# A change to a kernel

A Trainium2 kernel in raw Bass. Each change is traced through the code before it is run; then its result is given, and at the end why.

## The inputs

From the reference program:

~~~python
D_MODEL = 1024
BATCH = 1
SEQ = 256
DEPTH = 1
HEAD_DIM = 128
HEADS_PER_GROUP = 4
ATTN_GROUPS = ((128, 1), (512, 4), (2048, 16))
N_ATTN_GROUPS = len(ATTN_GROUPS)
ATTN_HEADS = HEADS_PER_GROUP * N_ATTN_GROUPS
ATTN_QK_WIDTH = ATTN_HEADS * HEAD_DIM
ATTN_OUT_WIDTH = HEADS_PER_GROUP * HEAD_DIM
BLOCK = 128
ROPE_THETA = 500000.0
ROPE_DIM = HEAD_DIM // 4
SSM_WIDTH = 512
SSM_GROUP = 16
SSM_GROUPS = SSM_WIDTH // SSM_GROUP
SSM_STATE = 64
DT_MIN = 0.001
DT_MAX = 0.1
D_FF = -(-8 * D_MODEL // (3 * 256)) * 256
PLE_DIM = 256
EPS = 1e-6
IN_WIDTH = 3 * ATTN_QK_WIDTH + SSM_WIDTH + 2 * D_MODEL
DEPTH_2 = 2
GRID_W = 64
CTX_LEN = 256
N_MIXERS = 4
Q_BLOCK = 128
ROPE_THETA_2 = 10000.0
NORM_EPS = 1e-6
CONV_WIDTH = 31
CONV_PAD = CONV_WIDTH // 2
GQA_HEADS = 16
GQA_KV_HEADS = 4
GQA_GROUP = GQA_HEADS // GQA_KV_HEADS
GQA_HEAD_DIM = D_MODEL // GQA_HEADS
POOL_WINDOWS = (2, 4, 8, 16)
POOL_GROUP = D_MODEL // len(POOL_WINDOWS)
MLA_HEADS = 16
MLA_NOPE = 64
MLA_V = 64
def setup_inputs(seed=0):
    out = dict(first_inputs(seed))
    for name, value in second_inputs(seed + 1).items():
        if name != "x":
            out[name + "_2"] = value
    return out
def setup_inputs(seed=0):
    import zlib
    import numpy as np
    out = dict(_drawn_inputs(seed))
    spreads = {}
    factors = {'g_mix': 3.822,
     'a_re': 8.0,
     'a_im': 3.353,
     'log_dt': 3.443,
     'b_re': 4.783,
     'b_im': 4.719,
     'c_re': 4.659,
     'c_im': 4.687,
     'ctx_2': 4.027,
     'norm1_g_2': 5.177,
     'conv_b_dw_2': 8.0,
     'conv_ln_g_2': 5.015,
     'conv_ln_b_2': 8.0,
     'gqa_q_norm_2': 8.0,
     'gqa_k_norm_2': 8.0}
    for name, (base, spread) in spreads.items():
        noise = np.random.default_rng([zlib.crc32(name.encode()), seed]).standard_normal(out[name].shape)
        drawn = base * np.exp(spread * noise) if base else spread * noise
        out[name] = __import__('jax').numpy.asarray(drawn.astype(out[name].dtype))
    for name, factor in factors.items():
        out[name] = (out[name] * factor).astype(out[name].dtype)
    return out
~~~

## The kernel

This version passes the check below. Parts that the changes do not touch are left out, as marked.

~~~python
from contextlib import ExitStack
import numpy as np
import concourse.bass as bass
from concourse import mybir
ALU = mybir.AluOpType
ACT = mybir.ActivationFunctionType
F32 = mybir.dt.float32
F32R = mybir.dt.float32r
I32 = mybir.dt.int32
AX_X = mybir.AxisListType.X
P = 128
TR = 8
D = 1024
KD = D // P
T1 = 256
HD = 128
NHG = 4
# ... lines 18 to 36 left out
PHASES = [("in", 28), ("attnproj", 2), ("glu", 4), ("out", 4), ("ffn", 22), ("down", 11), ("ple", 5),
          ("pw1", 8), ("pw2", 4), ("ff1a", 16), ("ff2a", 16), ("qkv", 6), ("wo", 4), ("ff1b", 16), ("ff2b", 16)]
FIRST = {}
_b = 0
for _name, _n in PHASES:
    FIRST[_name] = _b
# ... lines 43 to 46 left out
MODS = 48
HALVES = 48
class Pos:
    def __init__(self, b, l, i=0):
        self.b, self.l, self.q, self.k, self.h = b + 4 * i, l + 4 * i, b // 4 + i, b % 4, l // 2 + 2 * i
        self.least = l
def each_block(eng, phase, body, roll=True):
    b0, n = FIRST[phase], COUNT[phase]
    l = 0
    while l < n:
        if roll and l >= 4 and (b0 + l) % 4 == 0 and n - l >= 8:
            quads = (n - l - 1) // 4
            with eng.Fori(0, quads) as i:
                for k in range(4):
                    body(Pos(b0 + l + k, l + k, i))
            l += 4 * quads
# ... lines 63 to 76 stand in the diff
CW = sum(w for _, w in CONSTS)
def program(nc, I, out):
    ctx = ExitStack()
    with ctx:
        def sb(name, shape, dt=F32):
            return ctx.enter_context(nc.sbuf_tensor(name, shape, dt))
        def sem(name):
            return ctx.enter_context(nc.semaphore(name))
# ... lines 85 to 89 left out
        X = sb("X", [P, 2, KD, T1])
        cst = sb("cst", [P, CW])
        C = {}
# ... lines 93 to 97 left out
        rstd = sb("rstd", [P, 512])
# ... lines 99 to 101 left out
        scc = sb("scc", [P, 46])
        stat = sb("stat", [P, 64])
        A = sb("A", [P, 22016])
        def area(start, n):
            return A[:, start:start + n]
# ... lines 107 to 143 left out
        hid1 = area(0, DFF // P * T1)
        sg1 = area(6144, 1024).rearrange("p (r w) -> p r w", r=2)
        tg1 = area(7168, 1024).rearrange("p (r w) -> p r w", r=2)
        pin = area(8192, 512)
# ... lines 148 to 166 stand in the diff
        gtab = area(17408, 512).rearrange("p (s t) -> p s t", s=2)
        gt1 = area(4608, 1024).rearrange("p (r w) -> p r w", r=2)
# ... lines 169 to 172 left out
        pb = [ctx.enter_context(nc.psum_tensor(f"bank{n}", [P, 512], F32)) for n in range(8)]
        landed = [sem(f"raw_landed{n}") for n in range(RAW)]
        whi_ready = sem("whi_ready")
        wlo_ready = sem("wlo_ready")
        block_done = sem("block_done")
# ... lines 178 to 184 stand in the diff
        mod_ready = sem("mod_ready")
        x_landed = sem("x_landed")
        cst_landed = sem("cst_landed")
        ssm_landed = sem("ssm_landed")
        mask_landed = sem("mask_landed")
# ... lines 190 to 196 stand in the diff
        ctx_summed = sem("ctx_summed")
        ctx_std = sem("ctx_std")
# ... lines 199 to 204 left out
        nlo_ready = sem("nlo_ready")
        evac = {name: sem("evac_" + name) for name, _ in PHASES}
# ... lines 207 to 242 left out
        sig_ready = sem("sig_ready")
# ... lines 244 to 250 left out
        xlo_ready = sem("x_lo_ready")
        plep_ready = sem("plep_ready")
# ... lines 253 to 264 stand in the diff
        cen_ready = sem("centred_ready")
        vsq_ready = sem("var_sq_ready")
        vsum_done = sem("var_sum_done")
        lstd_ready = sem("ln_std_ready")
        lnx_ready = sem("ln_scaled_ready")
        lns_ready = sem("ln_silu_ready")
        lny_ready = sem("ln_silu_product_ready")
        lnhi_ready = sem("ln_hi_ready")
# ... lines 273 to 279 stand in the diff
        gq_n = sem("gq_normed")
        gq_rot = sem("gq_rotated")
# ... lines 282 to 321 left out
        def _(sync):
            def load(phase, p):
                if p.least >= 4 or FIRST[phase] >= 4:
                    sync.wait_ge(wlo_ready, p.b - 3)
                src = source(phase, p)
                dst = raw[:, p.k, :].rearrange("p (c m) -> p c m", c=src.shape[1])
                sync.dma_start(dst, src).then_inc(landed[p.k], 16)
            def load_mod(layer, t):
                ring_, landed_ = (modraw1, modraw1_landed) if layer else (modraw, modraw_landed)
                n = len(landed_)
# ... lines 332 to 339 stand in the diff
                    for l in range(28):
                        load(name, Pos(l, l))
                        if l == 1:
                            sync.dma_start(crw, I["ct"]).then_inc(ssm_landed, 16)
                            sync.dma_start(bl, I["bl"]).then_inc(ssm_landed, 16)
                        if 4 <= l:
                            load_mod(0, 2 * (l - 4))
                            load_mod(0, 2 * (l - 4) + 1)
                        if l == 4:
                            sync.dma_start(msk[:, 0:1152], I["masks"]).then_inc(mask_landed, 16)
                    continue
                if name == "out":
                    sync.wait_ge(s_used, TR)
                    sync.wait_ge(roped, 12)
                    sync.wait_ge(y_done, NTILE)
                    sync.dma_start(X[:, 1, :, :], I["ctx"]).then_inc(ctx_landed, 16)
# ... lines 356 to 376 stand in the diff
            sync.wait_ge(out_stored, 64)
        NU = [4, 4, 4, 8, 8, 8, 4]
# ... lines 379 to 382 left out
        SUM_BANK = [7, 0, 0, 2, 7, 7, 7]
# ... lines 384 to 401 left out
        def sums(pe, r):
            for u in range(NSQ[r]):
                pe.wait_ge(sq_ready, SQBASE[r] + u + 1)
                s = flat(SQ_AT[r], u)
                if NSQ[r] == 4:
                    mm = sum_pair(pe, pb[SUM_BANK[r]][:, 0:256], s, u)
                else:
                    mm = pe.matmul(pb[SUM_BANK[r]][:, :], C["ones"], s, start=(u == 0), stop=(u == 7))
                mm.then_inc(sq_used, 1)
        def std(act, r):
            w = 256 if NSQ[r] == 4 else 512
            act.wait_ge(sq_used, SQBASE[r + 1])
            act.activation(rstd[:, 0:w], pb[SUM_BANK[r]][:, 0:w], ACT.Sqrt, scale=1.0 / D, bias=epsb).then_inc(std_ready, 1)
        def hi_parts(act, r):
            for u in range(NU[r]):
                act.wait_ge(n_ready, NBASE[r] + u + 1)
                act.activation(ahi[:, 512 * u:512 * u + 512], flat(NB_AT[r], u), ACT.Copy).then_inc(nhi_ready, 1)
        def lo_parts(pool, r):
            for u in range(NU[r]):
                pool.wait_ge(nhi_ready, NBASE[r] - 4 * (r > 2) + u + 1)
                pool.tensor_tensor(alo[:, 512 * u:512 * u + 512], flat(NB_AT[r], u),
                                   ahi[:, 512 * u:512 * u + 512].bitcast(F32), ALU.subtract).then_inc(nlo_ready, 1)
        def wait_norm(pe, r, kc=None):
# ... lines 425 to 430 stand in the diff
        ROT_BANK = [0, 1, 0, 5, 4, 7]
        def units_of(l):
            return [e for e in range(6) if UNIT_BLOCK[e] == l]
        @block.scalar
        def _(act):
            chain = [0]
            def link(ins):
                chain[0] += 1
                ins.then_inc(ach, 1)
                act.wait_ge(ach, chain[0])
            def hi(p_b, q, k):
# ... lines 442 to 444 left out
                act.activation(whi[:, k % 2, :], raw[:, kk, :], ACT.Copy).then_inc(whi_ready, 1)
# ... lines 446 to 449 left out
            act.dma_start(cst[:, :], I["consts"]).then_inc(cst_landed, 16)
            act.dma_start(posw[:, 0, :].bitcast(I32), I["pos"]).then_inc(pos_landed, 16)
# ... lines 452 to 490 left out
            def attention_out(n):
                c0 = 2048 + 256 * (n // 2) + 128 * (n % 2)
                act.wait_ge(o_done, n + 1)
                act.activation(ahi[:, c0:c0 + 128], pb[6][:, 0:128], ACT.Copy).then_inc(ohi_ready, 1)
# ... lines 495 to 505 left out
            def yhi(c):
                act.wait_ge(gelu_ready, c + 1)
                act.activation(ahi[:, 3072 + 256 * c:3328 + 256 * c], u_s[:, c, :], ACT.Copy).then_inc(yhi_ready, 1)
            def mod_rows(layer, m):
                n = 6 * layer + m
# ... lines 511 to 518 stand in the diff
                    mod_rows(0, (l - 6) // 4)
                attention_early(l - GATE0)
                ahead(p)
                bank = pb[l % 2][:, :].rearrange("p (a t) -> p a t", a=2)
                act.wait_ge(block_done, p.b + 1)
                if l < Q0:
                    act.activation(u_s[:, 2 * l:2 * l + 2, :], bank, ACT.Copy).then_inc(evac["in"], 1)
                    if l == 1:
                        rotary_sines()
                elif l < K0:
                    act.activation(q_s[:, 2 * (l - Q0):2 * (l - Q0) + 2, :], bank, ACT.Copy).then_inc(evac["in"], 1)
                elif l < V0:
                    act.activation(k_s[:, 2 * (l - K0):2 * (l - K0) + 2, :], bank, ACT.Copy).then_inc(evac["in"], 1)
                elif l < GATE0:
                    if l == V0:
                        act.wait_ge(ct_ready, 1)
                    act.activation(v_s[:, :, 256 * (l - V0):256 * (l - V0) + 256], bank, ACT.Copy)\
                       .then_inc(evac["in"], 1)
# ... lines 537 to 615 left out
            for l in range(5):
# ... lines 617 to 623 left out
                else:
                    act.activation(area(8704 + 512 * (l - 1), 512), pb[3 + l][:, :], ACT.Sigmoid).then_inc(sig_ready, 1)
# ... lines 626 to 630 left out
            squares(act, 2, lambda u: [(evac["ple"], u + 1)])
            std(act, 2)
            last_ahead("ple")
            act.wait_ge(ctx_summed, 4)
            act.activation(rstd[:, 256:512], pb[1][:, 256:512], ACT.Sqrt, scale=1.0 / D, bias=epsb)\
# ... lines 636 to 674 stand in the diff
                    for m in range(2):
# ... lines 676 to 694 stand in the diff
                    act.wait_ge(vsum_done, u - 3)
# ... lines 696 to 702 stand in the diff
                   .then_inc(lns_ready, 1)
                if u >= 1:
                    v = u - 1
                    act.wait_ge(lny_ready, v + 1)
                    act.activation(ahi[:, 512 * v:512 * v + 512], cacc[:, v, :, :].rearrange("p s t -> p (s t)"),
                                   ACT.Copy).then_inc(lnhi_ready, 1)
            act.wait_ge(lny_ready, KD)
            act.activation(ahi[:, 512 * 7:4096], cacc[:, 7, :, :].rearrange("p s t -> p (s t)"),
                           ACT.Copy).then_inc(lnhi_ready, 1)
# ... lines 712 to 715 left out
            def relus(p):
# ... lines 717 to 719 left out
                for m in range(1 if one else 2):
                    if one:
                        n, w = p.l, 32 + p.l
                        par, src = (p.least % 2), pb[p.k]
                        first = p.least < 2
                    else:
                        n, w = p.l * 2 + m, p.l * 2 + m
                        par, src = m, pb[2 * p.k + m]
# ... lines 728 to 766 left out
            def head_std(e):
                n = UNITS[e]
                act.wait_ge(gq_ms, e + 1)
                act.activation(gsq[:, 512 * n:512 * n + 512], pb[MS_BANK[e]][:, :], ACT.Sqrt, scale=1.0 / 64,
                               bias=epsb).then_inc(gq_std, 1)
# ... lines 772 to 831 left out
        def _(dve):
            chain = [0]
            def link(ins):
                chain[0] += 1
                ins.then_inc(dch, 1)
                dve.wait_ge(dch, chain[0])
# ... lines 838 to 1126 left out
                    dve.tensor_tensor(xu, xu, s.rearrange("p (a t) -> p a t", a=2), ALU.add).then_inc(evac["ple"], 1)
# ... lines 1128 to 1133 left out
            def norm_mod(r, layer, shift, g):
# ... lines 1135 to 1138 left out
                for u in range(NU[r]):
                    nb = ring(NB_AT[r], u)
                    if u >= 4:
                        dve.wait_ge(nlo_ready, nb0 + u - 3)
# ... lines 1143 to 1147 left out
                    else:
                        link(dve.tensor_tensor(nb, X[:, 0, 2 * u:2 * u + 2, :],
                                               rstd[:, 0:256].unsqueeze(1).broadcast_to([P, 2, T1]), ALU.mult))
                        for a in range(2):
                            c = 2 * u + a
                            i = dve.tensor_scalar(nb[:, a, :], nb[:, a, :], amul[:, c, 0:1],
                                                  mods[:, layer, 8 * shift + c, 0:1], ALU.mult, ALU.add)
                    i.then_inc(n_ready, 1)
            last_ahead("ple")
            dve.wait_ge(ctx_std, 1)
# ... lines 1158 to 1195 stand in the diff
            dve.wait_ge(lstd_ready, 1)
            link(dve.reciprocal(rstd[:, :], rstd[:, :]))
            for u in range(KD):
                cu = cacc[:, u, :, :].rearrange("p s t -> p (s t)")
                link(dve.tensor_tensor(cu, cu, rstd[:, :], ALU.mult))
                dve.tensor_scalar(cu, cu, C["lng"][:, u:u + 1], C["lnb"][:, u:u + 1], ALU.mult, ALU.add)\
                   .then_inc(lnx_ready, 1)
                if u >= 1:
# ... lines 1204 to 1206 left out
                    dve.tensor_tensor(cv, cv, csq[:, v % 4, :], ALU.mult).then_inc(lny_ready, 1)
            cv = cacc[:, 7, :, :].rearrange("p s t -> p (s t)")
            dve.wait_ge(lns_ready, 8)
            dve.tensor_tensor(cv, cv, csq[:, 3, :], ALU.mult).then_inc(lny_ready, 1)
# ... lines 1211 to 1246 left out
            def head_rotate(e):
                n = UNITS[e]
                x = area(512 * n, 512)
                if n < 4:
                    part = x.rearrange("p (a t) -> p a t", a=2)
# ... lines 1252 to 1254 left out
                else:
                    part, rot = x[:, 0:256], pb[ROT_BANK[e]][:, 0:256]
# ... lines 1257 to 1320 left out
        def _(pool):
            chain = [0]
            def link(ins):
                chain[0] += 1
                ins.then_inc(pch, 1)
                pool.wait_ge(pch, chain[0])
# ... lines 1327 to 1382 left out
            for n in range(8):
                pool.wait_ge(evac["in"], GATE0 + n + 1)
# ... lines 1385 to 1394 left out
            hidden_lo(0, 0, 11, 512, hid1, 2048)
            pool.wait_ge(phi_ready, 1)
# ... lines 1397 to 1416 stand in the diff
                                   ahi[:, 512 * u:512 * u + 512].bitcast(F32), ALU.subtract).then_inc(lnlo_ready, 1)
            lo_parts(pool, 4)
# ... lines 1419 to 1442 left out
        def _(pe):
# ... lines 1444 to 1450 left out
            def feature_block(p, kn, outs, at, t, chunk_wait=None, free=False):
                pe.wait_ge(wlo_ready, p.b + 1)
                (wh, wl), w = tiles(p, kn)
                ms = range(w // P)
                for c, m in ([(c, m) for c in range(kn) for m in ms] if (chunk_wait or free) and t == 512 else
                             [(c, m) for m in ms for c in range(kn)]):
                    if chunk_wait and m == 0:
                        chunk_wait(c)
                    mm = three(outs(m), wh[:, c, P * m:P * m + P], wl[:, c, P * m:P * m + P],
                               ahi[:, at + t * c:at + t * c + t], alo[:, at + t * c:at + t * c + t],
                               c == 0, c == kn - 1)
                    if free and m == ms[-1] and c in (1, 3):
                        mm.then_inc(chunks_free, 1)
                mm.then_inc(block_done, 1)
            def token_block(p, t, na):
                pe.wait_ge(wlo_ready, p.b + 1)
                (wh, wl), _ = tiles(p, KD)
                for a in range(na):
                    for c in range(KD):
                        x0 = t * c + P * a
                        bank = pb[(p.l % 2 if na == 2 else 2 + a // 2)]
                        mm = three(bank[:, 256 * (a % 2):256 * (a % 2) + 256], ahi[:, x0:x0 + P], alo[:, x0:x0 + P],
                                   wh[:, c, :], wl[:, c, :], c == 0, c == KD - 1)
                mm.then_inc(block_done, 1)
            def row_block(p, at, t, last, bank0=0, tile_wait=None):
# ... lines 1476 to 1479 left out
                for c, m in ([(c, m) for m in range(8) for c in range(2)] if last else
# ... lines 1481 to 1484 left out
                    mm = three(o_, wh[:, c, P * m:P * m + P], wl[:, c, P * m:P * m + P],
                               ahi[:, s + t * c:s + t * c + t], alo[:, s + t * c:s + t * c + t],
                               p.least == 0 and c == 0 and m % per == 0, last and c == 1,
                               skip_group_check=True)
# ... lines 1489 to 1507 stand in the diff
                pick = C["ident"].rearrange("p (g w) -> p g w", g=4)[:, :, 0:2]
                for n in range(2):
                    x0 = 256 + 16 * m + 8 * n
                    mm = pe.matmul(pb[7][:, x0:x0 + 8], modrow[layer][:, m % 2, P * n:P * n + P], pick,
                                   start=True, stop=True)
                mm.then_inc(mod_turned, 1)
            pe.wait_ge(cst_landed, 16)
            sums(pe, 0)
            def ssm_bu(j):
                r = 32 * (j % 4)
                if j == 0:
                    pe.wait_ge(ssm_landed, 32)
                    pe.wait_ge(evac["in"], 2)
                if j >= 2:
                    pe.wait_ge(bu_used, j - 1)
                for s in range(2):
                    mm = pe.matmul(half(2 + 2 * (j % 2), s), bl[r:r + 32, j // 4, s, :], u_s[r:r + 32, j // 4, :],
                                   start=True, stop=True)
                mm.then_inc(bu_done, 1)
            def ssm_y(j):
# ... lines 1528 to 1533 left out
                for s in range(2):
                    mm = pe.matmul(pb[6][r:r + 32, 256 * (c % 2):256 * (c % 2) + 256], ct[:, s, j, :],
# ... lines 1536 to 1544 left out
            def scores(n):
# ... lines 1546 to 1550 left out
                for kt in range(1 + qt):
                    for g in range(NG):
                        mm = pe.matmul(pb[4 + kt][:, P * g:P * g + P], q_s[:, NHG * g + h, P * qt:P * qt + P],
                                       k_s[:, NHG * g + h, P * kt:P * kt + P], start=True, stop=True)
                mm.then_inc(s_done, 1)
            def turn_probs(n):
# ... lines 1557 to 1559 left out
                for kt in range(1 + n % 2):
                    for g in range(NG):
                        x0 = 384 * kt + P * g
                        mm = pe.transpose(pb[2 + kt][:, P * g:P * g + P], pr[:, n % 2, x0:x0 + P], C["ident"])
                mm.then_inc(pt_done, 1)
            def weigh(n):
# ... lines 1566 to 1572 left out
                for kt in range(1 + qt):
                    for g in range(NG):
                        mm = pe.matmul(pb[6][:, 0:128], v_s[:, kt, P * (NHG * g + h):P * (NHG * g + h) + P],
# ... lines 1576 to 1626 left out
            def pe_ffn(p):
                if p.least >= 4:
                    pe.wait_ge(evac["ffn"], 2 * p.h - 2)
                feature_block(p, KD, lambda m: half(p.k, m), 0, T1,
                              (lambda c: wait_norm(pe, 1, c)) if p.least == 0 else None)
# ... lines 1632 to 1636 left out
            for l in range(5):
# ... lines 1638 to 1640 left out
                else:
                    feature_block(p, KD, lambda m: half(3 + l, m), 0, T1,
# ... lines 1643 to 1647 left out
                        sum_pair(pe, pb[1][:, 256:512], flat(SQ_AT[3], u), u).then_inc(ctx_summed, 1)
# ... lines 1649 to 1660 stand in the diff
                    t = pieces.pop(0)
                    most -= 1
# ... lines 1663 to 1692 stand in the diff
                p = Pos(FIRST["pw2"] + l, l)
# ... lines 1694 to 1698 left out
                feature_block(p, KD, lambda m: pb[2 * p.k + m][:, :], 0, 512,
                              (lambda c: pe.wait_ge(lnlo_ready, c + 1)) if l == 0 else None)
            pe.wait_ge(evac["pw2"], 8)
            sums(pe, 4)
            def pe_ff1(p, one, r):
                if p.least >= 4:
                    pe.wait_ge(relu_ready, 32 + p.l - 3 if one else 2 * p.l - 6)
                feature_block(p, KD, (lambda m: half(p.k, m)) if one else (lambda m: pb[2 * p.k + m][:, :]), 0,
                              T1 if one else 512, (lambda c: wait_norm(pe, r, c)) if p.least == 0 else None,
                              not one and p.least == 15)
            each_block(pe, "ff1a", lambda p: pe_ff1(p, False, 4))
            def pe_ff2(p, name, n, at, t):
                pe.wait_ge(hlo_ready, n + 1 + p.l)
                row_block(p, at, t, p.least == COUNT[name] - 1, 0 if t == 512 else 4,
                          (lambda m: pe.wait_ge(relu_ready, 25 + m)) if t == 512 and p.least == 0 else None)
# ... lines 1714 to 1731 left out
            for l in range(7):
# ... lines 1733 to 1737 left out
                elif l < 6:
                    pe.wait_ge(wlo_ready, p.b + 1)
                    (wh, wl), _ = tiles(p, KD)
                    for m in range(2):
                        for c in range(KD):
                            mm = three(half(2 + l, m), wh[:, c, P * m:P * m + P], wl[:, c, P * m:P * m + P],
# ... lines 1744 to 1752 left out
            def gscores(h):
# ... lines 1754 to 1765 left out
                for qt in range(2):
                    mm = pe.matmul(pb[2 * (h % 2) + qt][:, :], qg[l0:l0 + 64, c, P * qt:P * qt + P],
# ... lines 1768 to 1830 left out
    return dict(ident=np.eye(P, dtype=f), ones=np.ones((P, P), f), halves=halves, rotg=rot, invf=invf), \
        gtab, np.concatenate(masks, axis=1)
def kernel(**a):
# ... lines 1834 to 1841 left out
        return np.concatenate([chunked(v[0]), chunked(v[1])], axis=1)
    parts = dict(own)
    parts.update(
        gmix=chunked(a["g_mix"][0]), gffn=chunked(a["g_ffn"][0]), gfinal=chunked(a["g_final"]),
        convb=chunked(a["conv_b_dw_2"][0]), lng=chunked(a["conv_ln_g_2"][0]), lnb=chunked(a["conv_ln_b_2"][0]),
# ... lines 1847 to 1858 left out
    for part, (b, c) in enumerate(((a["b_re"], a["c_re"]), (a["b_im"], a["c_im"]))):
        b4 = b[0].reshape(4, 4, 2, 64, 16)
        c4 = c[0].reshape(NTILE, 2, 16, 64)
        for g in range(2):
            bl[:, :, g, :, part, g, :] = b4[:, :, g].transpose(1, 0, 3, 2)
            ct[g, :, part, :, g, :] = c4[:, g].transpose(2, 0, 1)
    bl = np.ascontiguousarray(bl.transpose(0, 2, 3, 1, 4, 5, 6)).reshape(P, 1024)
    ct = ct.reshape(P, 1024)
# ... lines 1867 to 1882 stand in the diff
        sent[f"in_{name}"] = v
        aps[name] = nc.dram_tensor(f"in_{name}", v.shape, mybir.dt.from_np(v.dtype), kind="ExternalInput").ap()
    out = nc.dram_tensor("out_t", (P, KD, T1), F32, kind="ExternalOutput").ap()
# ... lines 1886 to 1889 left out
~~~

## The check

Each version is built for the chip and then run in the instruction-level simulator with its race detector on. The run must end, and the outputs must be finite and agree with the reference within bounds. A version can fail by a data race, a semaphore race, a deadlock, NaN or inf, wrong values, a read of memory that it has not written, or a refusal by the build. The simulator fills memory that was never written with NaN and refuses most reads of bytes that still belong to an earlier tile.

## Change 1, to the kernel above

~~~diff
--- before.py
+++ after.py
@@ -63,14 +63,11 @@
         else:
             body(Pos(b0 + l, l))
             l += 1
-CONV_DVE = [(0, 0, 2), (2, 0, 2), (4, 0, 2), (5, 0, 2), (6, 0, 1)]
-CONV_POOL = [(1, 0, 2), (3, 0, 2), (6, 1, 1)]
-CONV_PE = [7]
 TAPS = 31
-CONV_ORDER = [0, 2, 1, 4, 3, 7, 5, 6]
-MOD_BEFORE = 12
-MOD_EVERY = 4
-MOD_AFTER = 13
+TAP_GROUPS = 8
+PADW = 288
+SHIFTW = 284
+MOD_IN_CONV = [2, 2, 2, 3, 3, 3, 3, 3]
 CONSTS = [("ident", 128), ("ones", 128), ("halves", 128), ("rotg", 128), ("invf", 1),
           ("gmix", 8), ("gffn", 8), ("gfinal", 8), ("convb", 8), ("lng", 8), ("lnb", 8), ("g1", 16), ("g2", 16),
           ("bmod", 96), ("qn", 1), ("kn", 1), ("dskip", 4), ("lr", 16), ("li", 16), ("ldt", 16), ("cc", 16)]
@@ -148,19 +145,18 @@
         plep = area(6144, 2048)
         hid = area(0, 32 * 512)
         rl = area(16384, 1024).rearrange("p (r w) -> p r w", r=2)
-        UPW = T1 + 30
-        upad = area(0, 16 * UPW).rearrange("p (c s t) -> p c s t", c=KD, s=2)
-        cacc = area(16 * UPW, 4096).rearrange("p (c s t) -> p c s t", c=KD, s=2)
-        SB2 = 16 * UPW + 4096
-        wdw = area(SB2, KD * 31).rearrange("p (c j) -> p c j", c=KD)
-        sgc = area(SB2 + 248, 1024).rearrange("p (r w) -> p r w", r=2)
-        ctp = area(SB2 + 248 + 1024, 1024).rearrange("p (r w) -> p r w", r=2)
-        mean_s = area(SB2 + 2296, 512)
-        csq = area(SB2 + 2808, 2048).rearrange("p (r w) -> p r w", r=4)
-        modrow = [t.rearrange("p (r w) -> p r w", r=2) for t in (rstd[:, :], area(SB2 + 4856, 512))]
-        diag = area(14336, 1024).rearrange("p (r w) -> p r w", r=8)
-        assert SB2 + 4856 + 512 <= 14336
-        modraw1 = area(15872, 6144).rearrange("p (r w) -> p r w", r=6)
+        cacc = area(0, 4096).rearrange("p (c s t) -> p c s t", c=KD, s=2)
+        stage = area(4096, 4 * 2 * PADW).rearrange("p (r m s t) -> p r m s t", r=2, m=2, s=2)
+        sgc = area(6400, 1024).rearrange("p (r w) -> p r w", r=2)
+        taps = area(7424, 4096).rearrange("p (r g q w) -> p r g q w", r=4, g=TAP_GROUPS, q=4)
+        shifted = area(11520, 2 * 16 * SHIFTW).rearrange("p (r q m s t) -> p r q m s t", r=2, q=4, m=2, s=2)
+        csq = area(11520, 2048).rearrange("p (r w) -> p r w", r=4)
+        mean_s = area(13568, 512)
+        assert 11520 + 2 * 16 * SHIFTW <= 20608
+        mr1 = sb("modraw1", [P, 3, 1024])
+        mw1 = sb("modrow1", [P, 2, 256])
+        modrow = [rstd[:, :].rearrange("p (r w) -> p r w", r=2), mw1]
+        modraw1 = [mr1[:, 0, :], mr1[:, 1, :], mr1[:, 2, :], area(20608, 1024)]
         qg = area(0, 2048).rearrange("p (c t) -> p c t", c=8)
         kg = area(2048, 1024).rearrange("p (c t) -> p c t", c=2)
         vg = area(3072, 1024).rearrange("p (a w) -> p a w", a=4)
@@ -178,7 +174,7 @@
         bank_done = sem("bank_done")
         chunks_free = sem("chunks_free")
         modraw_landed = [sem(f"modraw_landed{n}") for n in range(2)]
-        modraw1_landed = [sem(f"modraw1_landed{n}") for n in range(6)]
+        modraw1_landed = [sem(f"modraw1_landed{n}") for n in range(4)]
         modraw_used = sem("modraw_used")
         modrow_ready = sem("modrow_ready")
         mod_turned = sem("mod_turned")
@@ -190,7 +186,8 @@
         pos_landed = sem("pos_landed")
         ctx_landed = sem("ctx_landed")
         p_landed = sem("p_landed")
-        dw_landed = sem("dw_landed")
+        taps_landed = [sem(f"taps_landed{n}") for n in range(4)]
+        shifted_landed = [sem(f"shifted_landed{n}") for n in range(2)]
         gtab_landed = sem("gtab_landed")
         out_stored = sem("out_stored")
         ctx_squares = sem("ctx_squares")
@@ -253,12 +250,7 @@
         am_ready = sem("amul_ready")
         pad_ready = sem("pad_ready")
         u_ready = sem("conv_in_ready")
-        cp_ready = sem("conv_product_ready")
-        cp_used = sem("conv_product_used")
-        conv_pool = sem("conv_pool")
-        conv_dve = sem("conv_dve")
-        diag_ready = sem("diag_ready")
-        tap_done = sem("tap_done")
+        conv_done = sem("conv_chunk_done")
         conv_out = sem("conv_out")
         msum_done = sem("mean_done")
         mean_ready = sem("mean_ready")
@@ -273,7 +265,6 @@
         lnlo_ready = sem("ln_lo_ready")
         relu_ready = sem("relu_ready")
         hid_sq = sem("hidden_ready")
-        conv_init = sem("conv_init")
         gq_sq = sem("gq_squares")
         gq_ms = sem("gq_sums")
         gq_std = sem("gq_std")
@@ -332,8 +323,15 @@
                 if t >= n:
                     sync.wait_ge(modraw_used, layer * HALVES + t - n + 1)
                 m, c = divmod(t, KD)
-                sync.dma_start(ring_[:, t % n, :], I["w_mod"][layer][P * c:P * c + P, D * m:D * m + D])\
-                    .then_inc(landed_[t % n], 16)
+                dst = ring_[t % n] if layer else ring_[:, t % n, :]
+                sync.dma_start(dst, I["w_mod"][layer][P * c:P * c + P, D * m:D * m + D]).then_inc(landed_[t % n], 16)
+            def load_taps(c):
+                if c == 0:
+                    sync.wait_ge(evac["ple"], 4)
+                    sync.wait_ge(nlo_ready, 16)
+                if c >= 4:
+                    sync.wait_ge(conv_done, c - 3)
+                sync.dma_start(area(7424 + 1024 * (c % 4), 1024), I["w_dw"][c]).then_inc(taps_landed[c % 4], 16)
             sync.dma_start(X[:, 0, :, :], I["x"]).then_inc(x_landed, 16)
             for name, _ in PHASES:
                 if name == "in":
@@ -356,21 +354,36 @@
                     sync.wait_ge(o_done, TR)
                     sync.dma_start(pin, I["p"]).then_inc(p_landed, 16)
                 if name == "pw1":
-                    for l in range(8):
+                    for l in range(6):
                         load(name, Pos(FIRST[name] + l, l))
                         if l == 4:
-                            sync.wait_ge(nlo_ready, 16)
-                        if l >= 4:
-                            load_mod(1, l - 4)
-                    load_mod(1, 4)
-                    load_mod(1, 5)
-                else:
-                    each_block(sync, name, lambda p: load(name, p))
+                            load_taps(0)
+                            load_taps(1)
+                            for t in range(3):
+                                load_mod(1, t)
+                    t = 3
+                    for l in range(6, 8):
+                        load_mod(1, t)
+                        load_mod(1, t + 1)
+                        t += 2
+                        load(name, Pos(FIRST[name] + l, l))
+                    for l in range(2):
+                        load("pw2", Pos(FIRST["pw2"] + l, l))
+                    for c in range(2, KD):
+                        load_taps(c)
+                        for _ in range(MOD_IN_CONV[c]):
+                            load_mod(1, t)
+                            t += 1
+                    continue
                 if name == "pw2":
-                    for t in range(6, HALVES):
+                    for l in range(2, 4):
+                        load(name, Pos(FIRST[name] + l, l))
+                    for t in range(t, HALVES):
                         load_mod(1, t)
                     sync.wait_ge(modraw_used, 2 * HALVES)
                     sync.dma_start(gtab, I["gtab"]).then_inc(gtab_landed, 16)
+                    continue
+                each_block(sync, name, lambda p: load(name, p))
             for u in range(4):
                 sync.wait_ge(evac["ff2b"], 2 * (u + 1))
                 sync.dma_start(out[:, 2 * u:2 * u + 2, :], X[:, 0, 2 * u:2 * u + 2, :]).then_inc(out_stored, 16)
@@ -425,6 +438,10 @@
             n = NU[r] if kc is None else (kc // 2 + 1 if NU[r] == 4 else kc + 1)
             pe.wait_ge(nlo_ready, NBASE[r] - 4 * (r > 2) + n)
         epsb = stat[:, 60:61]
+        def pw1_bank(l):
+            return 4 * (l // 2 % 2) + 2 * (l % 2) if l < 6 else 2 * (l % 2)
+        def half(bank, m):
+            return pb[bank][:, 256 * m:256 * m + 256]
         UNITS = [4, 5, 0, 1, 2, 3]
         UNIT_BLOCK = [0, 0, 2, 3, 4, 5]
         MS_BANK = [0, 1, 2, 3, 2, 3]
@@ -511,8 +528,8 @@
                 act.wait_ge(modraw_used, HALVES * layer + KD * (m + 1))
                 if m >= 2:
                     act.wait_ge(mod_turned, n - 1)
-                bank = pb[2 + m % 2] if layer else pb[7]
-                act.activation(modrow[layer][:, m % 2, :], bank[:, 0:256], ACT.Copy).then_inc(modrow_ready, 1)
+                sums_ = half(6, m % 2) if layer else pb[7][:, 0:256]
+                act.activation(modrow[layer][:, m % 2, :], sums_, ACT.Copy).then_inc(modrow_ready, 1)
             for l in range(28):
                 p = Pos(l, l)
                 if l % 4 == 2 and l > 2:
@@ -636,39 +653,26 @@
                .then_inc(ctx_std, 1)
             squares(act, 3, lambda u: [(n_ready, NBASE[2] + u + 1)])
             std(act, 3)
-            act.dma_start(wdw, I["w_dw"]).then_inc(dw_landed, 16)
             hi_parts(act, 3)
             ph[0] = "pw1"
-            taps = [(i, j) for i in range(len(CONV_POOL)) for j in range(TAPS)]
-            def diagonal(i):
-                if i >= 8:
-                    act.wait_ge(tap_done, i - 7)
-                act.activation(diag[:, i % 8, :], C["ident"], ACT.Copy,
-                               scale=wdw[:, CONV_PE[i // TAPS], i % TAPS:i % TAPS + 1]).then_inc(diag_ready, 1)
-            def convolved(n):
-                c = CONV_PE[n]
-                act.wait_ge(tap_done, TAPS * (n + 1))
-                act.activation(cacc[:, c, :, :], pb[n][:, :].rearrange("p (s t) -> p s t", s=2), ACT.Identity,
+            def shift_copies(h):
+                act.wait_ge(u_ready, 2 * h + 2)
+                if h >= 2:
+                    act.wait_ge(conv_done, 2 * h - 2)
+                for j in range(4):
+                    for q in range(4):
+                        act.dma_start(shifted[32 * j:32 * j + 32, h % 2, q, :, :, :],
+                                      stage[32 * q:32 * q + 32, h % 2, :, :, j:j + SHIFTW])\
+                           .then_inc(shifted_landed[h % 2], 16)
+            def convolved(c):
+                act.wait_ge(conv_done, c + 1)
+                act.activation(cacc[:, c, :, :], pb[4 + c % 2][:, :].rearrange("p (s t) -> p s t", s=2), ACT.Identity,
                                bias=C["convb"][:, c:c + 1]).then_inc(conv_out, 1)
-            def products(p, most):
-                while taps and most > 0 and (p is None or CONV_POOL[taps[0][0]][0] // 2 * 2 + 1 < p.l):
-                    i, j = taps.pop(0)
-                    c, s, ns = CONV_POOL[i]
-                    most -= 1
-                    src = upad[:, c, s:s + ns, j:j + T1]
-                    if j == 0:
-                        act.wait_ge(dw_landed, 16)
-                        act.wait_ge(pad_ready, 1)
-                        act.wait_ge(u_ready, c + 1)
-                        act.activation(cacc[:, c, s:s + ns, :], src, ACT.Identity, bias=C["convb"][:, c:c + 1],
-                                       scale=wdw[:, c, 0:1]).then_inc(conv_init, 1)
-                        continue
-                    n = (TAPS - 1) * i + j - 1
-                    if n >= 2:
-                        act.wait_ge(cp_used, n - 1)
-                    act.activation(ctp[:, n % 2, 0:T1 * ns].rearrange("p (s t) -> p s t", s=ns), src, ACT.Copy,
-                                   scale=wdw[:, c, j:j + 1]).then_inc(cp_ready, 1)
             def act_pw1(p):
+                h = p.least // 2
+                if p.least == 7:
+                    convolved(0)
+                    convolved(1)
                 ahead(p)
                 if p.least % 2:
                     act.wait_ge(block_done, p.b + 1)
@@ -676,19 +680,16 @@
                         n = p.l - 1 + m
                         if n >= 2:
                             act.wait_ge(u_ready, n - 1)
-                        act.activation(sgc[:, m, :], pb[2 * p.k + m][:, :], ACT.Sigmoid).then_inc(sig_ready, 1)
-                products(p, 7)
+                        act.activation(sgc[:, m, :], pb[pw1_bank(p.least) + m][:, :], ACT.Sigmoid).then_inc(sig_ready, 1)
+                    shift_copies(h)
             each_block(act, "pw1", act_pw1, roll=False)
             mod_rows(1, 0)
-            for i in range(len(CONV_PE) * TAPS):
-                diagonal(i)
-                products(None, 1)
-            products(None, 6)
-            convolved(0)
-            for m in range(1, 4):
-                products(None, 5)
-                mod_rows(1, m)
-            products(None, 1000)
+            for c in range(2, KD):
+                convolved(c)
+                if c == 4:
+                    mod_rows(1, 1)
+            mod_rows(1, 2)
+            mod_rows(1, 3)
             for u in range(KD):
                 act.wait_ge(cen_ready, u + 1)
                 if u >= 4:
@@ -696,7 +697,7 @@
                 act.activation(csq[:, u % 4, :], cacc[:, u, :, :].rearrange("p s t -> p (s t)"), ACT.Square)\
                    .then_inc(vsq_ready, 1)
             act.wait_ge(vsum_done, KD)
-            act.activation(rstd[:, :], pb[6][:, :], ACT.Sqrt, scale=1.0 / D, bias=epsb).then_inc(lstd_ready, 1)
+            act.activation(rstd[:, :], pb[1][:, :], ACT.Sqrt, scale=1.0 / D, bias=epsb).then_inc(lstd_ready, 1)
             for u in range(KD):
                 act.wait_ge(lnx_ready, u + 1)
                 act.activation(csq[:, u % 4, :], cacc[:, u, :, :].rearrange("p s t -> p (s t)"), ACT.Sigmoid)\
@@ -1158,38 +1159,24 @@
             link(dve.reciprocal(rstd[:, 256:512], rstd[:, 256:512]))
             norm_mod(3, 0, 0, C["g1"][:, 0:8])
             ph[0] = "pw1"
-            taps = [(i, j) for i in range(len(CONV_DVE)) for j in range(TAPS)]
-            def convolve(p, most):
-                while taps and most > 0 and (p is None or CONV_DVE[taps[0][0]][0] // 2 * 2 + 1 <= p.l):
-                    i, j = taps.pop(0)
-                    c, s, ns = CONV_DVE[i]
-                    most -= 1
-                    src, acc = upad[:, c, s:s + ns, j:j + T1], cacc[:, c, s:s + ns, :]
-                    if j == 0:
-                        dve.wait_ge(dw_landed, 16)
-                        dve.wait_ge(pad_ready, 1)
-                        dve.wait_ge(u_ready, c + 1)
-                        link(dve.tensor_scalar(acc, src, wdw[:, c, 0:1], C["convb"][:, c:c + 1], ALU.mult, ALU.add))
-                    elif j < 30:
-                        link(dve.scalar_tensor_tensor(acc, src, wdw[:, c, j:j + 1], acc, ALU.mult, ALU.add))
-                    else:
-                        dve.scalar_tensor_tensor(acc, src, wdw[:, c, j:j + 1], acc, ALU.mult, ALU.add)\
-                           .then_inc(conv_dve, 1)
             def dve_pw1(p):
                 if p.least % 2:
+                    h = p.least // 2
+                    if p.least == 1:
+                        dve.wait_ge(pad_ready, 1)
+                    if h >= 2:
+                        dve.wait_ge(shifted_landed[h % 2], 256)
                     for m in range(2):
                         c = p.l - 1 + m
                         dve.wait_ge(sig_ready, 15 + c + 1)
-                        dve.tensor_tensor(upad[:, c, :, 15:15 + T1],
+                        dve.tensor_tensor(stage[:, h % 2, m, :, 15:15 + T1],
                                           sgc[:, m, :].rearrange("p (s t) -> p s t", s=2),
-                                          pb[2 * ((p.k + 3) % 4) + m][:, :].rearrange("p (s t) -> p s t", s=2),
+                                          pb[pw1_bank(p.least - 1) + m][:, :].rearrange("p (s t) -> p s t", s=2),
                                           ALU.mult).then_inc(u_ready, 1)
                 ahead(p)
-                convolve(p, 10)
             each_block(dve, "pw1", dve_pw1, roll=False)
-            convolve(None, 1000)
             dve.wait_ge(msum_done, 1)
-            link(dve.tensor_scalar(mean_s, pb[6][:, :], 1.0 / D, None, ALU.mult))
+            link(dve.tensor_scalar(mean_s, pb[0][:, :], 1.0 / D, None, ALU.mult))
             for u in range(KD):
                 cu = cacc[:, u, :, :].rearrange("p s t -> p (s t)")
                 dve.tensor_tensor(cu, cu, mean_s, ALU.subtract).then_inc(cen_ready, 1)
@@ -1397,20 +1384,11 @@
             pool.tensor_tensor(alo[:, 3584:4096], pin, ahi[:, 3584:4096].bitcast(F32), ALU.subtract)\
                 .then_inc(plo_ready, 1)
             pool.wait_ge(evac["ple"], 4)
-            pool.memset(upad[:, :, :, 0:15], 0.0)
-            pool.memset(upad[:, :, :, 15 + T1:UPW], 0.0).then_inc(pad_ready, 1)
+            for r in range(2):
+                pool.memset(stage[:, r, :, :, 0:15], 0.0)
+                i = pool.memset(stage[:, r, :, :, 15 + T1:PADW], 0.0)
+            i.then_inc(pad_ready, 1)
             lo_parts(pool, 3)
-            for i, (c, s, ns) in enumerate(CONV_POOL):
-                acc = cacc[:, c, s:s + ns, :]
-                pool.wait_ge(conv_init, i + 1)
-                for j in range(1, 31):
-                    n = 30 * i + j - 1
-                    pool.wait_ge(cp_ready, n + 1)
-                    if j > 1:
-                        pool.wait_ge(cp_used, n)
-                    pool.tensor_tensor(acc, acc, ctp[:, n % 2, 0:T1 * ns].rearrange("p (s t) -> p s t", s=ns),
-                                       ALU.add)\
-                        .then_inc(cp_used, 1)
             for u in range(KD):
                 pool.wait_ge(lnhi_ready, u + 1)
                 pool.tensor_tensor(alo[:, 512 * u:512 * u + 512], cacc[:, u, :, :].rearrange("p s t -> p (s t)"),
@@ -1489,19 +1467,18 @@
                     if last and c == 1 and m % per == per - 1 and m < 7:
                         mm.then_inc(bank_done, 1)
                 mm.then_inc(block_done, 1)
-            def half(bank, m):
-                return pb[bank][:, 256 * m:256 * m + 256]
             def mod_piece(layer, t):
                 m, c = divmod(t, KD)
-                bank = pb[2 + m % 2] if layer else pb[7]
+                sums_ = half(6, m % 2) if layer else pb[7][:, 0:256]
                 ring_, landed_ = (modraw1, modraw1_landed) if layer else (modraw, modraw_landed)
                 r, k = divmod(t, len(landed_))
+                w = ring_[k] if layer else ring_[:, k, :]
                 if c == 0 and m >= 1 + layer:
                     pe.wait_ge(modrow_ready, 6 * layer + m - layer)
                 pe.wait_ge(landed_[k], 16 * (r + 1))
                 for n in range(4):
-                    mm = pe.matmul(bank[32 * n:32 * n + 32, 0:256], scc[:, 2 * c:2 * c + 32],
-                                   ring_[:, k, 256 * n:256 * n + 256], start=(c == 0), stop=(c == KD - 1))
+                    mm = pe.matmul(sums_[32 * n:32 * n + 32, :], scc[:, 2 * c:2 * c + 32],
+                                   w[:, 256 * n:256 * n + 256], start=(c == 0), stop=(c == KD - 1))
                 mm.then_inc(modraw_used, 1)
             def mod_turn(layer, m):
                 pe.wait_ge(modrow_ready, 6 * layer + m + 1)
@@ -1649,12 +1626,6 @@
             sums(pe, 2)
             pe.wait_ge(std_ready, 3)
             sums(pe, 3)
-            for l in range(8):
-                p = Pos(FIRST["pw1"] + l, l)
-                if l >= 4:
-                    pe.wait_ge(u_ready, 2 * ((l - 4) // 2 + 1))
-                feature_block(p, KD, lambda m: pb[2 * p.k + m][:, :], 0, 512,
-                              (lambda c: wait_norm(pe, 3, c)) if l == 0 else None)
             pieces = list(range(HALVES))
             def mod_pieces(most):
                 while pieces and most > 0:
@@ -1663,30 +1634,49 @@
                     mod_piece(1, t)
                     if t % KD == 5 and KD < t < 5 * KD:
                         mod_turn(1, t // KD - 1)
-            mod_pieces(MOD_BEFORE)
+            def pw1_block(l):
+                p = Pos(FIRST["pw1"] + l, l)
+                if l >= 4:
+                    pe.wait_ge(u_ready, 6 if l >= 6 else 2)
+                feature_block(p, KD, lambda m: pb[pw1_bank(l) + m][:, :], 0, 512,
+                              (lambda c: wait_norm(pe, 3, c)) if l == 0 else None)
+            def convolve(c):
+                r, m = c // 2 % 2, c % 2
+                pe.wait_ge(taps_landed[c % 4], 16 * (c // 4 + 1))
+                if m == 0:
+                    pe.wait_ge(shifted_landed[r], 256 * (c // 4 + 1))
+                if c == 0:
+                    pe.wait_ge(u_ready, 4)
+                if c >= 2:
+                    pe.wait_ge(conv_out, c - 1)
+                for g in range(TAP_GROUPS):
+                    for q in range(4):
+                        mm = pe.matmul(pb[4 + c % 2][32 * q:32 * q + 32, :], taps[:, c % 4, g, q, :],
+                                       shifted[:, r, q, m, :, 4 * g:4 * g + T1], start=(g == 0),
+                                       stop=(g == TAP_GROUPS - 1))
+                mm.then_inc(conv_done, 1)
+            def channel_sum(c):
+                pe.wait_ge(conv_out, c + 1)
+                return pe.matmul(pb[0][:, :], C["ones"], cacc[:, c, :, :], start=(c == 0), stop=(c == KD - 1))
+            for l in range(6):
+                pw1_block(l)
+            for c in range(2):
+                convolve(c)
+                mod_pieces(MOD_IN_CONV[c])
+            for l in range(6, 8):
+                pw1_block(l)
             pe.wait_ge(u_ready, KD)
-            for i in range(len(CONV_PE) * TAPS):
-                n, j = divmod(i, TAPS)
-                pe.wait_ge(diag_ready, i + 1)
-                pe.matmul(pb[n][:, :], diag[:, i % 8, :], upad[:, CONV_PE[n], :, j:j + T1],
-                          start=(j == 0), stop=(j == TAPS - 1)).then_inc(tap_done, 1)
-                if i % MOD_EVERY == MOD_EVERY - 1:
-                    mod_pieces(1)
-            mod_pieces(MOD_AFTER)
-            for i, c in enumerate(CONV_ORDER):
-                for n, part in enumerate(CONV_DVE):
-                    if part[0] == c:
-                        pe.wait_ge(conv_dve, n + 1)
-                for n, part in enumerate(CONV_POOL):
-                    if part[0] == c:
-                        pe.wait_ge(cp_used, (TAPS - 1) * (n + 1))
-                if c in CONV_PE:
-                    pe.wait_ge(conv_out, CONV_PE.index(c) + 1)
-                mm = pe.matmul(pb[6][:, :], C["ones"], cacc[:, c, :, :], start=(i == 0), stop=(i == KD - 1))
-            mm.then_inc(msum_done, 1)
+            for c in range(2, KD):
+                convolve(c)
+                mod_pieces(MOD_IN_CONV[c])
+                channel_sum(c - 2)
+            mod_pieces(4)
+            channel_sum(6)
+            channel_sum(7).then_inc(msum_done, 1)
+            mod_pieces(4)
             for u in range(KD):
                 pe.wait_ge(vsq_ready, u + 1)
-                pe.matmul(pb[6][:, :], C["ones"], csq[:, u % 4, :], start=(u == 0), stop=(u == KD - 1))\
+                pe.matmul(pb[1][:, :], C["ones"], csq[:, u % 4, :], start=(u == 0), stop=(u == KD - 1))\
                   .then_inc(vsum_done, 1)
             mod_pieces(HALVES)
             for l in range(4):
@@ -1867,16 +1857,23 @@
     wq = a["gqa_w_qkv_2"][0]
     wqkv = np.concatenate([wq[:, :D].reshape(D, 2, 2, 4, 64).transpose(0, 1, 3, 2, 4).reshape(D, D), wq[:, D:]], axis=1)
     wo = a["gqa_w_o_2"][0].reshape(2, 2, 4, 64, D).transpose(0, 2, 1, 3, 4).reshape(D, D)
+    w_taps = np.zeros((TAP_GROUPS * 4, D), f)
+    w_taps[:TAPS] = a["conv_w_dw_2"][0]
+    w_taps = w_taps.reshape(TAP_GROUPS, 4, KD, 4, 32)
+    tap_blocks = np.zeros((KD, 4, 32, TAP_GROUPS, 4, 32), f)
+    for ch in range(32):
+        tap_blocks[:, :, ch, :, :, ch] = w_taps[..., ch].transpose(2, 1, 0, 3)
+    tap_blocks = tap_blocks.reshape(KD, P, 1024)
     arrays = dict(
         x=tokens(a["x"][0]), ctx=tokens(a["ctx_2"][0]), p=tokens(a["p"][0, 0]).reshape(P, 512), consts=consts,
         bl=bl, ct=ct, pos=np.broadcast_to(a["positions"], (32, T1)), gtab=gtab, masks=masks,
-        w_dw=a["conv_w_dw_2"][0].T.reshape(KD, P, 31).transpose(1, 0, 2),
+        w_dw=tap_blocks,
         w_in=a["w_in"][0], w_attn_proj=a["w_attn_proj"][0], w_glu_a=a["w_glu_a"][0], w_glu_b=a["w_glu_b"][0],
         w_out=a["w_out"][0], w_ffn_gate=a["w_ffn_gate"][0], w_ffn_up=a["w_ffn_up"][0],
         w_ffn_down=a["w_ffn_down"][0], w_ple_gate=a["w_ple_gate"][0], w_ple_proj=a["w_ple_proj"][0],
         pw1=a["conv_w_pw1_2"][0], pw2=a["conv_w_pw2_2"][0], w_qkv=wqkv, w_o=wo,
         w_mod=a["w_mod_2"], w_ff1=a["w_ff1_2"], w_ff2=a["w_ff2_2"])
-    nc = bacc.Bacc("TRN2", target_bir_lowering=False, num_devices=1)
+    nc = bacc.Bacc("TRN2", target_bir_lowering=False, num_devices=1, dynamic_dma_scratch_size=1024)
     aps, sent = {}, {}
     for name, v in arrays.items():
         v = np.ascontiguousarray(v)
~~~

### Trace

1. Hunks in diff order.
- Constants: CONV_*, MOD_BEFORE, MOD_EVERY and MOD_AFTER go; `MOD_IN_CONV = [2, 2, 2, 3, 3, 3, 3, 3]`, PADW and SHIFTW come.
- Areas: cacc, sgc, csq and mean_s move; stage, taps and shifted are new areas; mr1 and mw1 are new tensors; modraw1 falls from 6 slots to 4.
- Semaphores: taps_landed, shifted_landed and conv_done are added; the product and diagonal ones go.
- sync: load_taps, and a new order of pw1, pw2 and mod loads.
- Helpers: pw1_bank and half; layer 1 mod sums move from banks 2 and 3 to the halves of bank 6.
- ACT: shift_copies, convolved, a new mod_rows order, variance bank 1.
- DVE: writes stage instead of upad. Pool: pads stage; its accumulation goes.
- PE: tap-group convolution, channel_sum, and a new split of the mod pieces.
- Host: tap_blocks; a DMA scratch size of 1024.

2. Is the tap arithmetic right? `w_taps.reshape(TAP_GROUPS, 4, KD, 4, 32)` is (g, j, c, q, ch), and `.transpose(2, 1, 0, 3)` gives (c, j, g, q), matching `tap_blocks[:, :, ch, :, :, ch]`. Partition 32j+ch of shifted holds stage partition 32q+ch moved by j, so group g reads t+4g+j, which is tap 4g+j. Tap 31 is a zero weight. The largest stage column is 3+283 = 286 < 288, and columns 0:15 and 271:288 are memset. The last matmul slice is 28:284, inside SHIFTW. These indices close.

3. Do the four 32-partition convolution matmuls clear each other? The Trainium skill's PSUM page says a first matmul clears the bits of its bank in the quadrants written. Each q is its own quadrant of bank 4+c%2, so the four groups stay independent.

4. Are the pw1 banks free? Blocks 0..7 use first banks 0, 2, 4, 6, 0, 2, 0, 2. Block 4 waits for u_ready 2, which frees banks 0..3. `convolve(0)` waits for u_ready 4, which frees 4..7. Block 6 waits for u_ready 6. Banks 0 and 1 are reused for sums after u_ready 8. For the convolution banks, c=2 waits for conv_out 1 and c=7 for conv_out 6. All close.

5. Are stage and shifted reused in order? At h=2, DVE waits for shifted_landed[0] at 256, the sixteen copies of h=0 times 16. `shift_copies(2)` waits for conv_done 2 and `shift_copies(3)` for 4. `convolve(4)` waits for shifted_landed[0] at 512, the total of h=0 and h=2, so an intermediate count cannot satisfy it. Tap slot 0 is refilled for c=4 after conv_done 1. These close.

6. Is there space? New tensors take 3·1024·4 + 2·256·4 = 14336 bytes per partition. If the scratch was the skill's 16 KiB per partition, the reduction to 1024 bytes releases 15360. The old default is not printed, but the growth is covered on that figure. The new areas in A end at 21632 of 22016 floats. Whether the early stage pads at 4096..6400 meet the squares of r=2 or r=3 depends on SQ_AT, which is left out.

7. Can ACT reading one half of bank 6 overlap PE writing the other? `mod_rows(1, 0)` waits for modraw_used 56 and reads half 0. Piece 8 (m=1, c=0) skips `if c == 0 and m >= 1 + layer` and writes half 1 with nothing ordering it after that read. The addresses are disjoint, but the skill's PSUM page counts any two engines in one bank and quadrant as a collision. Old code used separate banks 2 and 3. This remains a possible fault, depending on timing and on whether the check works by bank.

8. Do tap and mod loads keep up with PE? The load of t waits for modraw_used 48+t-3. Sync issues t=3..6 around pw1 blocks 6 and 7, t=7,8 after taps 2, t=9..11 after taps 3, up to t=23 after taps 7. Taps 5 come behind t=14, which needs piece 10. PE does pieces 9, 10, 11 after `convolve(4)` and only then needs taps 5. Taps 7 come behind t=20, needing piece 16, and PE does 15..17 after `convolve(6)`. No cycle here.

9. Do ACT's mod_rows calls find enough pieces? Each piece raises modraw_used by one, and `mod_rows(1, m)` waits for `HALVES * layer + KD * (m + 1)`.
- m=0 needs 56, or 8 pieces. PE has 4 after c=0,1, 6 after c=2 and 9 after c=3. Satisfied.
- m=1 needs 64, or 16 pieces. ACT calls it after convolved(4); PE passes 12 (c=4), 15 (c=5) and 18 (c=6). `convolve(6)` needs conv_out 5, already given. Satisfied.
- m=2 needs 72, or 24 pieces. PE has 21 after c=7; the first `mod_pieces(4)` brings 25. Its turn at t=21 needs modrow_ready 8, given by m=1, and piece 24 needs 8 as well. Satisfied.
- m=3 needs 80, or 32 pieces. `channel_sum(7)` and the second `mod_pieces(4)` bring 29, so modraw_used stands at 77.

10. What does PE do next? It enters `pe.wait_ge(vsq_ready, u + 1)` with u=0. The remaining pieces come only in `mod_pieces(HALVES)` after that loop. vsq_ready is raised only by ACT's Square loop, which stands after `mod_rows(1, 3)` on ACT's queue. ACT waits for 80 while PE waits for vsq_ready 1.

11. Could the count be off? 2+2+2+3·5 = 21, plus 4 plus 4, is 29. The removed constants gave 12 + 31//4 + 13 = 12+7+13 = 32, exactly what m=3 needed. The shortfall is three pieces, and no other printed line increments modraw_used. DVE's centring and sync's loads cannot release either engine. This cycle holds on every schedule.

12. Weighing: the bank 6 overlap of step 7 would come earlier in time but is only possible; the ACT–PE cycle is certain. The forecast is a hang, with ACT in `mod_rows(1, 3)` and PE at the first vsq_ready wait.

Verdict before the run: it deadlocks (chance of passing: 3 in 100).

### Result

The version failed with a data race.

~~~text
PsumBankConflict: PSUM bank conflict (core 0): Activation READ(bank6) and the earlier PE WRITE(bank6) both use PSUM bank 6, partitions 0-31, and nothing orders them: the earlier instruction is PE instruction #4622 and engine Activation is only synchronized with PE instructions through #4621.
Prior Instruction I-9451 :  PE Matmult wait:S[modraw1_landed0]>=48 out=[dt.float32@bank6_set+256:[[512, 32], [1, 256]]] in=[dt.float32@modraw1_set:[[3072, 128], [1, 256]], dt.float32@scc_set:[[46, 128], [1, 32]]] start_tensor_calc=True stop_tensor_calc=False tile_size=(128, 32) tile_position=(0, 0) 
Current Instruction I-1459 : ACT Activation wait:S[modraw_used]>=56 out=[dt.float32@modrow1_set:[[512, 128], [1, 256]]] in=[dt.float32@bank6_set:[[512, 128], [1, 256]], 0, 1, 0] func=ActivationFunctionType.Copy  update:S[modrow_ready]++1
~~~

## Trying a fix

Step 7 found this fault: I-1459 is `mod_rows(1, 0)`, waiting for modraw_used 56; I-9451 is piece 8, PE #4622, writing bank 6 from column 256. Separate banks cure it; bank 3 is free by then. Steps 9 to 11's hang, 29 pieces against 32, needs mending too.

~~~diff
--- before.py
+++ after.py
@@ -529,5 +529,5 @@
                 if m >= 2:
                     act.wait_ge(mod_turned, n - 1)
-                sums_ = half(6, m % 2) if layer else pb[7][:, 0:256]
+                sums_ = half(3 if m % 2 else 6, 0) if layer else pb[7][:, 0:256]
                 act.activation(modrow[layer][:, m % 2, :], sums_, ACT.Copy).then_inc(modrow_ready, 1)
             for l in range(28):
@@ -1470,5 +1470,5 @@
             def mod_piece(layer, t):
                 m, c = divmod(t, KD)
-                sums_ = half(6, m % 2) if layer else pb[7][:, 0:256]
+                sums_ = half(3 if m % 2 else 6, 0) if layer else pb[7][:, 0:256]
                 ring_, landed_ = (modraw1, modraw1_landed) if layer else (modraw, modraw_landed)
                 r, k = divmod(t, len(landed_))
@@ -1674,5 +1674,5 @@
             channel_sum(6)
             channel_sum(7).then_inc(msum_done, 1)
-            mod_pieces(4)
+            mod_pieces(7)
             for u in range(KD):
                 pe.wait_ge(vsq_ready, u + 1)
~~~

Odd rows move to bank 3, first written by piece 8, after `pe.wait_ge(u_ready, KD)`; pieces 16 and 24 wait for the reads of rows 0 and 1. Pieces 21+4+7 = 32 bring modraw_used to 80, and the turn at piece 29 needs only modrow_ready 9. The risk lies in code not reached yet: `pw2` reusing bank 3, whose guard is left out but likely covered the old bank 3, and the aliased areas. Chance of passing: 77 in 100.

The patched version passed the check.

The run confirms that the patched version passes, with the bank conflict gone; it was not run on a chip. The patch cures the race: neighbouring m no longer share a bank. It gives up packing the layer 1 sums into bank 6. No run tested the bank change or the seven pieces alone, so no run shows the hang or the need for the three added pieces; both rest on the count. That the `pw2` guard covers bank 3 was a guess at left-out lines.

## Why change 1 failed

The rule, given by the message itself, is that two engines in one bank and quadrant need an order even on disjoint columns. Before the change, `pb[2 + m % 2]` gave neighbouring m separate banks, so `m >= 1 + layer` could safely skip m = 1. On the chip it could go wrong too: accesses that overlap in time raise an error and reads return wrong data.

The trace in hindsight. Step 7 found the exact pair, then left it "a possible fault, depending on timing and on whether the check works by bank", and step 12 ranked it below the cycle. It assumed that overlap in time decides the verdict. The check runs a race detector, and counts bank conflicts that nothing orders. The lack of order holds on every schedule, and it is met at m = 0, long before m = 3.

The count in steps 9 to 11 recounts correctly, and ACT's `mod_rows(1, 3)` stands before its Square loop. That hang is likely a real second fault, never seen in a run, since the race stopped the run first. The patched version lacks it: 32 pieces now stand before PE's first `vsq_ready` wait.

To carry over. When a change moves two alternating PSUM accumulators from separate banks into column halves of one bank, in the same quadrants, check that each engine's read is ordered against the next matmul into the other half. Where that order is absent, treat the bank conflict as certain for a race detector, whatever the timing.
